# A change to a kernel

A Trainium2 kernel in raw Bass. Each change is traced through the code before it is run; then its result is given, and at the end why.

## The inputs

From the reference program:

~~~python
D_MODEL = 1024
BATCH = 1
SEQ = 256
DEPTH = 2
N_MIXERS = 4
D_FF = 2816
NORM_EPS = 1e-6
ROPE_THETA = 500000.0
ROPE_FRACTION = 4
BLOCK = 128
NEG_INF = -1e30
SWA_HEADS = 16
SWA_KV_HEADS = 2
SWA_HEAD_DIM = 64
SWA_WINDOW = 128
GDN_HEADS = 8
GDN_HEAD_DIM = 128
GDN_CONV = 4
GDN_CHUNK = 64
SSD_D_INNER = 2 * D_MODEL
SSD_HEAD_DIM = 64
SSD_HEADS = SSD_D_INNER // SSD_HEAD_DIM
SSD_GROUPS = 4
SSD_STATE = 128
SSD_CONV = 4
SSD_CHUNK = 128
DIL_PATTERN = ((128, 1), (512, 4), (2048, 16))
DIL_HEADS = 16
DIL_KV_HEADS = 4
DIL_HEAD_DIM = 64
kernel_name = "hybrid_interleaved_swa_gdn_ssd_dilated"
~~~

The reference program's inputs, by name, type and shape:

~~~text
x: float32 [1, 256, 1024]
positions: int32 [1, 256]
l0_norms: float32 [6, 1024]
l0_ffn_w_in: float32 [2, 1024, 5632]
l0_ffn_w_out: float32 [2, 2816, 1024]
a_w_in: float32 [1024, 1280]
a_b_in: float32 [1280]
a_sinks: float32 [16]
a_w_out: float32 [1024, 1024]
l1_norms: float32 [6, 1024]
l1_ffn_w_in: float32 [2, 1024, 5632]
l1_ffn_w_out: float32 [2, 2816, 1024]
b_w_in: float32 [1024, 4112]
b_conv_w: float32 [4, 3072]
b_A_log: float32 [8]
b_dt_bias: float32 [8]
b_norm: float32 [128]
b_w_out: float32 [1024, 1024]
l2_norms: float32 [6, 1024]
l2_ffn_w_in: float32 [2, 1024, 5632]
l2_ffn_w_out: float32 [2, 2816, 1024]
c_w_in: float32 [1024, 5152]
c_conv_w: float32 [4, 3072]
c_conv_b: float32 [3072]
c_dt_bias: float32 [32]
c_A_log: float32 [32]
c_D: float32 [32]
c_norm: float32 [2048]
c_w_out: float32 [2048, 1024]
l3_norms: float32 [6, 1024]
l3_ffn_w_in: float32 [2, 1024, 5632]
l3_ffn_w_out: float32 [2, 2816, 1024]
d_w_in: float32 [1024, 4608]
d_w_out: float32 [1024, 1024]
~~~

## The kernel

This version passes the check below. Parts that the changes do not touch are left out, as marked.

~~~python
from contextlib import ExitStack
import numpy as np
import concourse.bass as bass
from concourse import mybir
F32 = mybir.dt.float32
F32R = mybir.dt.float32r
I32 = mybir.dt.int32
ALU = mybir.AluOpType
ACT = mybir.ActivationFunctionType
AX = mybir.AxisListType
P = 128
D = 1024
KT = D // P
TT = 2
S = TT * P
# ... lines 16 to 23 left out
NH, KVH, DH = 16, 2, 64
GQ = NH // KVH
QC, QKVC = NH * DH, (NH + 2 * KVH) * DH
# ... lines 27 to 34 stand in the diff
TAPS = 4
KBANK = [3, 3, 4, 5]
DBANK = [3, 0, 4, 5]
NBANK = [3, 0, 4, 5]
QKBANK = [3, 6, 7, 3]
CT = 3 * GH
# ... lines 41 to 43 left out
COLS = 12 * KT + 1
TOP, LOW = slice(0, 64), slice(64, 128)
STAGES = ["ffn", "swa", "ffn", "ffn", "gdn", "ffn"]
UNITS = {"ffn": 3 * STEPS, "swa": 9, "gdn": 21}
INPUTS = {"ffn": 1, "swa": 2, "gdn": 2}
UBASE = [sum(UNITS[s] for s in STAGES[:n]) for n in range(len(STAGES) + 1)]
TBASE = [sum(INPUTS[s] for s in STAGES[:n]) for n in range(len(STAGES) + 1)]
OUT_INPUTS = [TBASE[n] + 1 for n, s in enumerate(STAGES) if s != "ffn"]
FFN_OF = {n: i for i, n in enumerate(n for n, s in enumerate(STAGES) if s == "ffn")}
COEF = [0.5, 1.0, 0.5, 0.5, 1.0, 0.5]
# ... lines 54 to 57 left out
PI_BELOW = 3.1415925
def build(nc, x, positions, l0_norms, l0_ffn_w_in, l0_ffn_w_out, a_w_in, a_b_in, a_sinks, a_w_out,
# ... lines 60 to 63 left out
    with ExitStack() as ctx:
        def sb(name, shape, dt=F32):
            return ctx.enter_context(nc.sbuf_tensor(name, shape, dt))
        def sem(name):
            return ctx.enter_context(nc.semaphore(name))
# ... lines 69 to 71 left out
        xh = sb("xT_high", [P, KT, S], F32R)
        xl = sb("xT_low", [P, KT, S], F32R)
        hTh = sb("hT_high", [P, 2, S], F32R)
        hTl = sb("hT_low", [P, 2, S], F32R)
        xs = sb("x_rows", [P, TT, D])
        xg = sb("x_gained", [P, TT, D])
# ... lines 78 to 80 left out
        gcol = sb("gain_cols", [P, COLS])
        arena = sb("mixer_arena", [P, 8 * 2048 + 1024])
        ident = sb("ident", [P, P])
# ... lines 84 to 94 left out
        nsink = sb("minus_sinks", [P, NH])
        nm = sb("minus_rowmax", [P, TT, NH])
        rl = sb("row_sums", [P, TT, NH])
        es = sb("exp_sink", [P, TT, NH])
# ... lines 99 to 110 left out
        PS = ctx.enter_context(nc.psum_tensor("banks", [P, 8, 512], F32))
        def view(at, *shape):
            n = int(np.prod(shape))
            v = arena[:, at:at + n]
            if len(shape) == 2:
                v = v.rearrange("p (a b) -> p a b", a=shape[0])
            if len(shape) == 3:
                v = v.rearrange("p (a b c) -> p a b c", a=shape[0], b=shape[1])
            return v
        sg = view(14336, TT, FC)
        gated = view(14336 + 512, TT, FC)
        tmp = view(16384, 2, 512)
        qkv = view(0, TT, QKVC)
# ... lines 124 to 131 stand in the diff
        rope = view(9984, 4, GQ * HALF)
        ang = view(10496, 4, TT * HALF)
        cwr = view(10752, P)
        cwr_free = view(10880, TT * HALF)
        gqT = view(0, GH, S)
        vb = view(2048, TT, D)
        khat = view(4096, TT, D)
        Wm = view(6144, 2 * GH, P)
        Tm = view(8192, 2 * GH, P)
        khT = view(10240, GH, S)
        zs = view(12288, TT, D)
        stage = view(14336, TT, 512)
        Dm = view(14336, 2, 512)
        cacc = view(15360, 4, S)
        NM = view(15360, 2, 512)
        rT = view(16384, 4, S)
        R1 = view(16384, 2, 512)
        vn1v = [view(8192 + 512 * hg, 512) for hg in range(NG)]
# ... lines 150 to 155 stand in the diff
        PTm = junk[:, :, :].rearrange("p t d -> p (t d)").rearrange("p (b n) -> p b n", b=4)
        x_in = [sem(f"x_in{t}") for t in range(TT)]
        const_in, out_done, x_out = sem("const_in"), sem("out_done"), sem("x_out")
# ... lines 159 to 169 left out
        xg_ready, xT_ps, xT_hi, xT_lo = sem("xg_ready"), sem("xT_psum"), sem("xT_hi"), sem("xT_lo")
# ... lines 171 to 175 left out
        dve_own, pool_own = sem("dve_own"), sem("pool_own")
        trig, angle_done, cw_ps, cw_done = sem("trig"), sem("angles"), sem("conv_w_psum"), sem("conv_w")
        sp_ready, qkv_ready, rope_ready = sem("swa_proj"), sem("qkv_ready"), sem("rope_ready")
# ... lines 179 to 184 stand in the diff
            sem("gate_arg"), sem("gate_exp"), sem("gate_u"), sem("gate_ln"), sem("g_ready"), sem("beta_ready"))
        gc_ps, gc_done, gdl, eg_done, ekd_done = (
            sem("gcum_psum"), sem("gcum_done"), sem("decay_left"), sem("exp_g"), sem("exp_left"))
# ... lines 188 to 206 left out
        def own(eng, s):
            n = [0]
            def link(ins, wait=True):
                n[0] += 1
                ins.then_inc(s, 1)
                if wait:
                    eng.wait_ge(s, n[0])
                return n[0]
# ... lines 215 to 221 left out
                eng.wait_ge(w_used, used)
        def order(ti, m):
# ... lines 224 to 229 stand in the diff
            return ap.unsqueeze(1).to_broadcast([P, n, ap.shape[1]])
        def heads(ap, n=HG):
            return ap.rearrange("p (h d) -> p h d", h=n)
        block = ctx.enter_context(nc.Block())
        @block.sync
        def _(sp):
# ... lines 236 to 252 left out
            def first_units(w):
# ... lines 254 to 261 left out
                sp.dma_start(xs[:, 1, :], x[0, P:S, :]).then_inc(x_in[1], 16)
# ... lines 263 to 291 left out
            for m in range(2 * TT):
                t, cols = m // 2, slice(m % 2 * 512, m % 2 * 512 + 512)
# ... lines 294 to 297 left out
        def _(pool):
# ... lines 299 to 333 left out
            def angles():
# ... lines 335 to 345 left out
                turns, step = ang[:, 2, :], cwr_free
                for i, quarter in enumerate((0.0, 0.25)):
# ... lines 348 to 358 left out
                    ins = pool.tensor_scalar(r, r, PI_BELOW, -PI_BELOW, ALU.min, ALU.max)
# ... lines 360 to 362 left out
            def parity():
                pool.wait_ge(ident_built, 1)
                pairs = ident[:].rearrange("p (c h) -> p h c", h=2)
                link(pool.memset(even[:], 0.0))
                for h in range(2):
                    n = P // 2
                    while n > 1:
                        n //= 2
                        src = pairs[:, h, :] if n == P // 4 else dprod[:, 0:2 * n]
                        ins = pool.tensor_tensor(dprod[:, 0:n], src[:, 0:n], src[:, n:2 * n], ALU.add)
# ... lines 373 to 376 left out
            def power(out, src, scale, shift, n, final=None):
                v = pwv[:, 0:n]
                link(pool.tensor_scalar(v, src, scale, shift, ALU.mult, ALU.add))
                ins = pool.tensor_tensor(out if final is None else v, v, mhalf[:, 0:n], ALU.pow)
                if final is not None:
                    link(ins)
                    ins = pool.tensor_scalar(out, v, final, None, ALU.mult)
# ... lines 384 to 395 left out
            def swa():
                pool.wait_ge(trig, 1)
                for g, (c0, nh) in enumerate([(QC, KVH), (0, GQ), (512, GQ)]):
                    for t in range(TT):
                        pool.wait_ge(qkv_ready, 2 * g + t + 1)
                        ins = rope_group(t, c0, nh)
                        if g == 0:
                            link(ins)
                            src = qkv[:, t, QC:QC + P].rearrange("p (k d) -> p k d", k=KVH)
                            for dup in range(2):
                                dst = kdup[:, t, :].rearrange("p (k u d) -> p k u d", k=KVH, u=2)[:, :, dup, :]
                                ins = pool.tensor_copy(dst, src)
                                if dup == 0:
                                    link(ins)
                        ins.then_inc(rope_ready, 1)
# ... lines 411 to 417 stand in the diff
                    pool.tensor_tensor(rl[:, :, hs], rl[:, :, hs], es[:, :, hs], ALU.add).then_inc(den_done, 1)
            sm = [small[:, i, :, :] for i in range(20)]
            def fl(i):
                return small[:, i, :, :].rearrange("p t h -> p (t h)")
            def gdn():
                b_, a_ = sm[0], sm[1]
                pool.wait_ge(ba_rows, 2)
                link(pool.tensor_tensor(a_, a_, rows(dtb[:], TT), ALU.add))
                link(pool.tensor_scalar(sm[2], a_, 0.0, -2.0, ALU.max, ALU.mult))
                pool.tensor_tensor(sm[2], a_, sm[2], ALU.add).then_inc(gate_arg, 1)
                pool.wait_ge(gate_exp, 3)
                link(pool.tensor_scalar(sm[4], sm[4], 1.0, None, ALU.add))
                pool.tensor_scalar(sm[5], sm[3], 1.0, None, ALU.add).then_inc(gate_u, 1)
                pool.wait_ge(gate_u, 1)
                link(pool.tensor_scalar(sm[6], sm[5], -1.0, None, ALU.add))
# ... lines 433 to 439 left out
                def decays():
                    pool.wait_ge(gc_done, 2)
                    pool.tensor_tensor(sm[10], sm[10], sm[9], ALU.subtract).then_inc(gdl, 1)
                def k_scale(c):
                    hs = slice((c - 1) * HG, c * HG)
                    pool.wait_ge(kss_done, 2 * c)
                    for t in range(TT):
                        power(small[:, 15, t, hs], small[:, 14, t, hs], 1.0, EPS, HG).then_inc(rk_done, 1)
# ... lines 448 to 453 left out
                def q_scale(c):
                    hs = slice((c - 3) * HG, (c - 2) * HG)
# ... lines 456 to 460 left out
                def g_mask(b):
                    hg, t = divmod(b, 2)
                    pool.tensor_tensor(Tm[:, 4 * b:4 * b + 4, :], rows(lowS[:], HG),
                                       bc(small[:, 8, t, hg * HG:hg * HG + HG], P), ALU.mult).then_inc(gm_done, 1)
# ... lines 465 to 490 left out
                def masked(q):
                    level, b = divmod(q, 4)
                    if q == 0:
                        pool.wait_ge(chan_done, 24)
                        pool.wait_ge(n_done, 4)
                    elif q >= 2:
                        pool.wait_ge(y_ps, q - 1)
                    pool.tensor_tensor(heads(NM[:, q % 2, :]), heads(Nm[:, b, :]), rows(lvl[:, level, :], HG),
                                       ALU.mult).then_inc(nm_ready, 1)
# ... lines 500 to 502 left out
                for m in range(2 * NG):
                    t, hg = divmod(m, NG)
                    hs = slice(hg * HG, hg * HG + HG)
# ... lines 506 to 532 left out
        def _(act):
# ... lines 534 to 536 left out
            act.dma_start(gain_raw[COLS - 1:COLS, :], b_norm.rearrange("(a p) -> a p", a=1)).then_inc(gain_cols_in, 16)
            def hi(u, c, n=UNIT):
# ... lines 539 to 544 left out
                act.activation(whi[:, c % 3, 0:n], raw[:, c % 3, 0:n], ACT.Copy).then_inc(w_hi, 1)
            def hi_half(u, c, k):
# ... lines 547 to 550 left out
                act.activation(whi[:, c % 3, at], raw[:, c % 3, at], ACT.Copy).then_inc(w_hi if k else half_hi, 1)
            def hi_loop(base, j, c):
                act.wait_ge(raw_in[c % 3], j * 32 + 32 * (base // 3 + c // 3 + 1))
                act.wait_ge(w_used, j * 3 + (base + c - SLOTS + 1))
                act.activation(whi[:, c % 3, :], raw[:, c % 3, :], ACT.Copy).then_inc(w_hi, 1)
# ... lines 556 to 564 left out
            def turned(ti, m):
                t, h = order(ti, m)
                act.wait_ge(xT_ps, 4 * ti + m + 1)
                if ti in TBASE:
                    n = TBASE.index(ti)
                    if n == 0:
# ... lines 571 to 582 stand in the diff
                act.wait_ge(xsq[t], n + 1)
                for h in range(2):
                    act.activation(junk[:, t, h * 512:h * 512 + 512], PS[:, 2 * t + h, :], ACT.Square,
                                   scale=1.0 / (32 * COEF[n]), accum_out=yss[:, t, h:h + 1]).then_inc(ysq, 1)
            def first_piece(k):
# ... lines 588 to 591 left out
                at = slice(k * 512, k * 512 + 512)
                act.activation(whi[:, 0, at], raw[:, 0, at], ACT.Copy).then_inc(first_hi if k < 3 else w_hi, 1)
            def second_piece(i):
# ... lines 595 to 599 left out
                act.activation(whi[:, 1, at], raw[:, 1, at], ACT.Copy).then_inc(w_hi if i else second_hi, 1)
# ... lines 601 to 631 left out
            def ffn(n):
                f, base = FFN_OF[n], UBASE[n]
                def silu(j, banks=HBANK):
                    for t in range(TT):
# ... lines 636 to 641 left out
                        act.activation(sg[:, t, :], PS[:, banks[t], 0:FC], ACT.Silu,
                                       scale=rstd[:, t:t + 1]).then_inc(silu_done, 1)
                def turn(j, high=hTh[:, :, :]):
                    act.wait_ge(hT_ps, j + (STEPS * f + 1))
                    act.activation(high.rearrange("p k s -> p (k s)"), PS[:, 6, :], ACT.Copy).then_inc(hT_hi, 1)
# ... lines 647 to 664 left out
                silu(j)
                turn(j, lasth)
                hi(base + 3 * j + 3, 3)
# ... lines 668 to 680 stand in the diff
                def sink_exp(kv):
                    act.wait_ge(snk_in, kv + 1)
                    v = es[:, :, kv * GQ:(kv + 1) * GQ]
                    act.activation(v, v, ACT.Exp).then_inc(es_done, 1)
                turn(0)
                turn(1)
                turn(2)
# ... lines 688 to 707 stand in the diff
                    hi(base + c, c)
            def gdn(n):
                base = UBASE[n]
# ... lines 711 to 714 left out
                def turn_k(e):
                    hg, t = divmod(e, 2)
                    act.wait_ge(kT_ps, e + 1)
                    act.activation(khT[:, hg * HG:hg * HG + HG, t * P:(t + 1) * P], heads(PS[:, KBANK[e], :]),
                                   ACT.Copy).then_inc(kT_done, 1)
                def rows_of(c, t):
# ... lines 721 to 723 left out
                    act.activation(stage[:, t, :], PS[:, chunk_bank(c, t), :], ACT.Copy,
                                   scale=rstd[:, t:t + 1]).then_inc(ch_evac, 1)
                def z_of(c, t):
                    tile_done(act, t, ch_ready, c, base + 2 * c + 1)
                    act.activation(zs[:, t, (c - 7) * 512:(c - 6) * 512], PS[:, chunk_bank(c, t), :],
                                   ACT.Silu, scale=rstd[:, t:t + 1]).then_inc(z_done, 1)
                def first_tap(c):
                    for i in range(4):
# ... lines 732 to 735 left out
                        act.activation(cacc[:, i, :], PS[:, 6 + i // 2, (i % 2) * S:(i % 2 + 1) * S], ACT.Copy,
                                       scale=cw[:, 3 * CT + tile:3 * CT + tile + 1]).then_inc(tap_done, 1)
# ... lines 738 to 751 left out
                def pack(b):
                    act.wait_ge(n_done, b + 1)
                    nm = heads(Nm[:, b, :])
# ... lines 755 to 831 left out
                for q in range(nq):
# ... lines 833 to 837 left out
                    else:
                        act.activation(Dm[LOW, q % 2, 0:256], PS[LOW, q % 2, 0:256], ACT.Copy).then_inc(y_cp, 1)
# ... lines 840 to 844 left out
                for hg in range(NG):
                    act.wait_ge(c3["s1p"], hg + 1)
                    act.activation(NM[:, hg, :], PS[:, 4 + hg, :], ACT.Copy).then_inc(c3["s1"], 1)
                def sumsq(t, hg, v):
                    for i in range(HG):
                        h = hg * HG + i
                        last = act.activation(osqv[t][:, h * P:(h + 1) * P], v[:, i * P:(i + 1) * P], ACT.Square,
                                              accum_out=small[:, 18, t, h:h + 1])
# ... lines 853 to 870 left out
        def _(pe):
# ... lines 872 to 875 left out
            def turn_x(ti, m):
                t, h = order(ti, m)
                src = xs
                if ti in OUT_INPUTS:
                    src = xg
                    pe.wait_ge(xg_ready, 4 * OUT_INPUTS.index(ti) + m + 1)
                elif ti == 0:
                    pe.wait_ge(x_in[t], 16)
                else:
                    pe.wait_ge(x_half, 4 * (TBASE.index(ti) - 1) + m + 1)
# ... lines 886 to 892 stand in the diff
                wh = whi[:, c % 3, 0:nk * ncol].rearrange("p (k n) -> p k n", k=nk)
                wl = wlo[:, c % 3, 0:nk * ncol].rearrange("p (k n) -> p k n", k=nk)
                for k in ks or range(nk):
                    tok = slice(t * P, (t + 1) * P)
                    last = mm3(bank, xh[:, k0 + k, tok], xl[:, k0 + k, tok], wh[:, k, :], wl[:, k, :],
                               start and k == 0, stop and k == nk - 1)
                return last
            def down(c, t, sh, sl, start, stop, ks=(0, 1), between=None):
                for k in ks:
                    tok = slice(t * P, (t + 1) * P)
                    for h in range(2):
                        cols = slice(k * D + h * 512, k * D + h * 512 + 512)
                        pe.matmul(PS[:, 2 * t + h, :], sh[:, k, tok], whi[:, c % 3, cols],
                                  start=start and k == 0, stop=False)
                        pe.matmul(PS[:, 2 * t + h, :], sh[:, k, tok], wlo[:, c % 3, cols], start=False, stop=False)
                    if between:
                        between()
                    for h in range(2):
                        cols = slice(k * D + h * 512, k * D + h * 512 + 512)
# ... lines 912 to 914 left out
            def begin(n):
# ... lines 916 to 921 left out
                pe.wait_ge(xT_lo, 4 * ti + 1)
# ... lines 923 to 925 left out
            def ffn(n):
# ... lines 927 to 948 left out
                def step(j, first):
# ... lines 950 to 995 left out
                down(1, 1, hTh, hTl, False, False).then_inc(w_used, 1)
# ... lines 997 to 999 left out
            def out_proj(n, c0, turned=False):
                base, ti = UBASE[n], TBASE[n] + 1
                def part(i, t, ks=(0, 1), between=None):
                    pe.wait_ge(xT_lo, 4 * ti + 2 * (i // 2) + t + 1)
# ... lines 1004 to 1012 left out
                pe.wait_ge(xg_ready, 4 * OUT_INPUTS.index(ti) + 4)
# ... lines 1014 to 1025 left out
            def swa(n):
                base, ti = UBASE[n], TBASE[n]
                vcol = QC + P
                def turn_q(e):
                    for i in range(2):
                        for t in range(TT):
                            pair = 2 * e - 2 + i
                            last = pe.transpose(PS[:, QBANK[e], i * S + t * P:i * S + (t + 1) * P],
                                                qkv[:, t, pair * P:(pair + 1) * P], ident[:])
                    last.then_inc(sT_ps, 1)
# ... lines 1036 to 1066 stand in the diff
                wide(0, 0, kvbank[0], 2 * P, KT, 0, True, False, range(4))
                pe.wait_ge(xT_lo, 4 * ti + 2)
                wide(0, 0, kvbank[0], 2 * P, KT, 0, False, True, range(4, KT)).then_inc(sp_ready, 1)
# ... lines 1070 to 1072 left out
                turn_x(ti, 2)
                wide(1, 0, PS[:, 0, :], 512, 4, 0, False, False, (2, 3))
                turn_x(ti, 3)
                pe.wait_ge(xT_lo, 4 * ti + 3)
                wide(0, 1, kvbank[1], 2 * P, KT, 0, True, False, range(4))
                pe.wait_ge(xT_lo, 4 * ti + 4)
# ... lines 1079 to 1085 left out
                pe.wait_ge(qkv_ready, 2)
                for t in range(TT):
                    last = wide(3, t, PS[:, Q2BANK[t], :], 512, 4, 0, True, False)
                last.then_inc(w_used, 1)
                pe.wait_ge(w_lo, base + 5)
                wide(4, 0, PS[:, Q2BANK[0], :], 512, 4, 4, False, False, (0, 1))
# ... lines 1092 to 1098 stand in the diff
                pe.transpose(PS[:, 3, 0:TAPS * CT], cwr[0:TAPS * CT, :],
                             ident[0:TAPS * CT, 0:TAPS * CT]).then_inc(cw_ps, 1)
                pe.wait_ge(rope_ready, 4)
# ... lines 1102 to 1130 stand in the diff
            def gdn(n):
                base, ti = UBASE[n], TBASE[n]
                g_flat = small[:, 8, :, :].rearrange("p t h -> p (t h)")
                def col(i):
                    return slice(i * P, (i + 1) * P)
                def four(bank, lhs, rhs, start=True):
                    for i in range(HG):
                        last = pe.matmul(PS[:, bank, col(i)], lhs(i), rhs(i), start=start, stop=True)
# ... lines 1139 to 1339 left out
                for hg in range(NG):
                    pe.wait_ge(c3["s1"], hg + 1)
                    four(6 + hg, lambda i: khT[:, hg * HG + i, P:S], lambda i: NM[:, hg, col(i)]).then_inc(c3["zp"], 1)
                for hg in range(NG):
                    four(hg, lambda i: gqT[:, hg * HG + i, P:S], lambda i: NM[:, hg, col(i)]).then_inc(c3["ap"], 1)
# ... lines 1345 to 1361 left out
        def _(dve):
            link = own(dve, dve_own)
            def lo(u, c):
# ... lines 1365 to 1367 left out
                dve.tensor_tensor(wlo[:, c % 3, :], raw[:, c % 3, :], whi[:, c % 3, :], ALU.subtract).then_inc(w_lo, 1)
            def lo_half(u, c, k):
                dve.wait_ge(w_hi, u + 1)
                at = slice(k * UNIT // 2, (k + 1) * UNIT // 2)
                ins = dve.tensor_tensor(wlo[:, c % 3, at], raw[:, c % 3, at], whi[:, c % 3, at], ALU.subtract)
                if k:
                    ins.then_inc(w_lo, 1)
            def turned(ti, m):
                t, h = order(ti, m)
                dve.wait_ge(xT_hi, 4 * ti + m + 1)
                if ti in TBASE:
                    n = TBASE.index(ti)
# ... lines 1380 to 1396 stand in the diff
                for h in range(2):
                    dve.wait_ge(ysq, 2 * (TT * n + t) + h + 1)
# ... lines 1399 to 1401 left out
            def update(n, t, done):
                made = weighted_y(n, t)
                dve.wait_ge(yrs_ready, TT * n + t + 1)
                for h in range(2):
                    cols = slice(h * 512, h * 512 + 512)
                    dve.wait_ge(dve_own, made[h])
                    dve.scalar_tensor_tensor(out=xs[:, t, cols], in0=tmp[:, h, :], scalar=yrs[:, t:t + 1],
                                             in1=xs[:, t, cols], op0=ALU.mult, op1=ALU.add).then_inc(done, 1)
# ... lines 1410 to 1428 left out
            def enter(n):
# ... lines 1430 to 1440 left out
                else:
                    dve.wait_ge(gain_cols_ps, 1)
                    dve.tensor_copy(gcol[:], PS[:, 5, 0:COLS]).then_inc(gain_cols_done, 1)
# ... lines 1444 to 1454 left out
                dve.tensor_tensor_reduce(out=junk[:, 1, :], in0=xs[:, 1, :], in1=xs[:, 1, :], scale=1.0 / D,
                                         scalar=0.0, op0=ALU.mult, op1=ALU.add,
                                         accum_out=xss[:, 1:2]).then_inc(xsq[1], 1)
                turned(ti, 3)
                lo(UBASE[n] + 2, 2)
            def ffn(n):
# ... lines 1461 to 1467 left out
                def turn(j, high=hTh[:, :, :], low=hTl[:, :, :]):
                    dve.wait_ge(hT_hi, j + (STEPS * f + 1))
                    flat = "p k s -> p (k s)"
                    dve.tensor_tensor(low.rearrange(flat), PS[:, 6, :], high.rearrange(flat),
                                      ALU.subtract).then_inc(hT_lo, 1)
# ... lines 1473 to 1484 left out
                mul(j)
                turn(j, lasth, lastl)
# ... lines 1487 to 1511 stand in the diff
                        dve.scalar_tensor_tensor(out=qkv[:, t, c0:c0 + nc_], in0=PS[:, bank(t), 0:nc_],
                                                 scalar=rstd[:, t:t + 1], in1=bias[:, c0:c0 + nc_],
                                                 op0=ALU.mult, op1=ALU.add).then_inc(qkv_ready, 1)
                dve.wait_ge(rstd_ready, n + 1)
                rows_out(0, lambda t: 4 + t, QC, QKVC - QC, base + 1)
                lo(base + 3, 3)
                lo(base + 4, 4)
                rows_out(1, lambda t: t, 0, 512, base + 3)
                lo(base + 5, 5)
# ... lines 1521 to 1546 stand in the diff
                    lo(base + c, c)
            def gdn(n):
                base = UBASE[n]
                def f(i):
                    return small[:, i, :, :]
                def part(c):
                    hg = (CHUNKS[c][0] % D) // 512
                    return slice(hg * HG, hg * HG + HG), slice(hg * 512, hg * 512 + 512)
                def square_sums(c):
                    hs, cols = part(c)
                    for t in range(TT):
                        dve.wait_ge(ksq, 2 * (c - 1) + t + 1)
                        dve.tensor_reduce(small[:, 14, t, hs], heads(junk[:, t, 0:512]), AX.X,
                                          ALU.add).then_inc(kss_done, 1)
                def k_rows(c):
                    hs, cols = part(c)
                    for t in range(TT):
                        dve.wait_ge(rk_done, 2 * (c - 1) + t + 1)
                        dve.tensor_tensor(heads(khat[:, t, cols]), heads(PS[:, 4 + t, :]),
                                          bc(small[:, 15, t, hs], GD), ALU.mult).then_inc(kh_done, 1)
                def q_sums(c):
                    hs, cols = part(c)
# ... lines 1569 to 1571 left out
                def conv(c):
                    for pair in range(2):
                        at = {}
                        for k in range(1, TAPS):
                            for i in (2 * pair, 2 * pair + 1):
                                if k == 1:
                                    dve.wait_ge(tap_done, 4 * (c - 1) + 2 * pair + 2)
# ... lines 1579 to 1582 left out
                                ins = dve.scalar_tensor_tensor(
                                    out=cacc[:, i, k:], in0=PS[:, 6 + i // 2, x0:x0 + S - k],
                                    scalar=cw[:, col:col + 1], in1=cacc[:, i, k:], op0=ALU.mult, op1=ALU.add)
                                if k == TAPS - 1:
                                    ins.then_inc(conv_done, 1)
                                else:
                                    at[i] = link(ins, wait=False)
# ... lines 1590 to 1709 left out
                def output(t, hg):
                    hs, cols = part_of(hg)
# ... lines 1712 to 1714 left out
                def new_values(t, hg, bank, dst, p_, done):
                    hs, cols = part_of(hg)
# ... lines 1717 to 1786 left out
~~~

## The check

Each version is built for the chip and then run in the instruction-level simulator with its race detector on. The run must end, and the outputs must be finite and agree with the reference within bounds. A version can fail by a data race, a semaphore race, a deadlock, NaN or inf, wrong values, a read of memory that it has not written, or a refusal by the build. The simulator fills memory that was never written with NaN and refuses most reads of bytes that still belong to an earlier tile.

## Change 1, to the kernel above

~~~diff
--- before.py
+++ after.py
@@ -27,8 +27,9 @@
 ROT = DH // 4
 HALF = ROT // 2
 NEG = -1e30
-QBANK = [6, 4, 2, 5, 7]
-Q2BANK = [5, 7]
+QBANK = [5, 4, 2, 0, 1]
+Q2BANK = [6, 7]
+SETS = (0, 4)
 GH, GD = 8, 128
 HG = 4
 NG = GH // HG
@@ -124,8 +125,8 @@
         kdup = view(2560, TT, 2 * P)
         kT = view(3072, KVH, S)
         qT = view(3584, NH // 2, S)
-        sc = view(5632, 2, 384)
-        pr = view(6400, 3, 384)
+        pr = view(5632, 5, 384)
+        mx = view(10240, TT, NH)
         pT = view(7552, 2, 384)
         bias = view(8320, QKVC)
         smask = view(9600, 384)
@@ -150,6 +151,8 @@
         a1v = [view(9216 + 512 * hg, 512) for hg in range(NG)]
         ov = [khat[:, 0, :], vb[:, 0, :]]
         osqv = [khat[:, 1, :], view(11264, D)]
+        flat_hT = hTh[:, :, :].rearrange("p k s -> p (k s)")
+        ident_r, mask_r = flat_hT[:, 0:P], flat_hT[:, P:512]
         lasth, lastl = xh[:, KT - 2:KT, :], xl[:, KT - 2:KT, :]
         baT = cacc[0:2 * GH, 0, :]
         Nm = xg[:, :, :].rearrange("p t d -> p (t d)").rearrange("p (b n) -> p b n", b=4)
@@ -179,6 +182,7 @@
         sT_ps, sT_done = sem("qkT_psum"), sem("qkT_done")
         s_ready, s_masked, p_ready = sem("scores_ready"), sem("scores_masked"), sem("probs_ready")
         pT_ps, pT_done, pv_done = sem("probsT_psum"), sem("probsT_done"), sem("pv_done")
+        mask_ready, group_out = sem("mask_ready"), sem("head_group_out")
         snk_in, es_done, den_done = sem("sink_arg"), sem("exp_sink_done"), sem("den_done")
         ba_cols, ba_ps, ba_rows = sem("ba_cols"), sem("ba_psum"), sem("ba_rows")
         gate_arg, gate_exp, gate_u, gate_ln, g_ready, beta_ready = (
@@ -224,6 +228,8 @@
             return (m % 2, m // 2) if ti in OUT_INPUTS else (m // 2, m % 2)
         def chunk_bank(c, t):
             return 4 + t if c == 1 else 2 + t if c == 2 else (2 * (c - 3) + t) % 3
+        def turn_bank(ti):
+            return 4 if ti == OUT_INPUTS[0] else 6
         def bc(ap, n):
             return ap.unsqueeze(2).to_broadcast([P, ap.shape[1], n])
         def rows(ap, n):
@@ -411,7 +417,7 @@
                         pool.wait_ge(rope_ready, 2 * g + t + 1)
                 for kv in range(KVH):
                     hs = slice(kv * GQ, (kv + 1) * GQ)
-                    pool.wait_ge(s_masked, 2 * GQ * (kv + 1))
+                    pool.wait_ge(s_masked, GQ // 2 * (kv + 1))
                     pool.tensor_tensor(es[:, :, hs], nm[:, :, hs], rows(sink[:, hs], TT), ALU.add
                                        ).then_inc(snk_in, 1)
                     pool.wait_ge(es_done, kv + 1)
@@ -571,12 +577,12 @@
                         act.wait_ge(gain_cols_done, 1)
                     for k in range(4):
                         col = 2 * KT * n + 4 * h + k
-                        last = act.activation(xh[:, 4 * h + k, t * P:(t + 1) * P], PS[:, 6 + h, k * P:(k + 1) * P],
+                        last = act.activation(xh[:, 4 * h + k, t * P:(t + 1) * P], PS[:, turn_bank(ti) + h, k * P:(k + 1) * P],
                                               ACT.Copy, scale=gcol[:, col:col + 1])
                     last.then_inc(xT_hi, 1)
                     return
                 scale = gcol[:, COLS - 1:COLS] if ti == OUT_INPUTS[1] else 1.0
-                act.activation(xh[:, 4 * h:4 * h + 4, t * P:(t + 1) * P], heads(PS[:, 6 + h, :]),
+                act.activation(xh[:, 4 * h:4 * h + 4, t * P:(t + 1) * P], heads(PS[:, turn_bank(ti) + h, :]),
                                ACT.Copy, scale=scale).then_inc(xT_hi, 1)
             def square_y(n, t):
                 tile_done(act, t, y_ready, n + 1, UBASE[n + 1])
@@ -668,13 +674,16 @@
             def swa(n):
                 base = UBASE[n]
                 hi(base + 3, 3)
+                act.activation(ident_r, ident[:], ACT.Copy)
+                act.activation(mask_r, smask, ACT.Copy).then_inc(mask_ready, 1)
                 hi(base + 4, 4)
                 hi(base + 5, 5)
                 hi(base + 6, 6)
                 def turn(e):
                     act.wait_ge(sT_ps, e + 1)
                     if e == 0:
-                        act.activation(kT.rearrange("p k s -> p (k s)"), PS[:, 6, :], ACT.Copy).then_inc(sT_done, 1)
+                        act.activation(kT.rearrange("p k s -> p (k s)"), PS[:, QBANK[0], :], ACT.Copy
+                                       ).then_inc(sT_done, 1)
                     else:
                         act.activation(qT[:, 2 * e - 2:2 * e, :].rearrange("p k s -> p (k s)"),
                                        PS[:, QBANK[e], :], ACT.Copy).then_inc(sT_done, 1)
@@ -688,20 +697,21 @@
                 for h in range(NH):
                     if h == 2:
                         hi(base + 7, 7)
-                    if h == GQ + 1:
+                    if h == GQ:
                         sink_exp(0)
-                    if h == 7:
+                    if h == 6:
                         turn(3)
                         turn(4)
-                    act.wait_ge(s_masked, 2 * h + 2)
-                    if h >= 3:
-                        act.wait_ge(pT_ps, h - 2)
-                    act.activation(pr[:, h % 3, 0:P], sc[:, h % 2, 0:P], ACT.Exp, scale=-1.0,
+                    act.wait_ge(s_masked, h // 2 + 1)
+                    if h >= 5:
+                        act.wait_ge(pT_ps, h - 4)
+                    bank = SETS[h // 2 % 2] + h % 2
+                    act.activation(pr[:, h % 5, 0:P], PS[:, bank, 0:P], ACT.Exp, scale=DH ** -0.5,
                                    bias=nm[:, 0, h:h + 1], accum_out=rl[:, 0, h:h + 1])
-                    act.activation(pr[:, h % 3, P:384], sc[:, h % 2, P:384], ACT.Exp, scale=-1.0,
+                    act.activation(pr[:, h % 5, P:384], PS[:, bank, P:384], ACT.Exp, scale=DH ** -0.5,
                                    bias=nm[:, 1, h:h + 1], accum_out=rl[:, 1, h:h + 1]).then_inc(p_ready, 1)
+                sink_exp(1)
                 turned(TBASE[n] + 1, 0)
-                sink_exp(1)
                 for m in range(1, 4):
                     turned(TBASE[n] + 1, m)
                 for c in range(8, 10):
@@ -886,7 +896,7 @@
                 if t:
                     pe.wait_ge(xT_lo, 4 * ti + (m if ti in OUT_INPUTS else m - 1))
                 for k in range(4):
-                    last = pe.transpose(PS[:, 6 + h, k * P:(k + 1) * P],
+                    last = pe.transpose(PS[:, turn_bank(ti) + h, k * P:(k + 1) * P],
                                         src[:, t, (4 * h + k) * P:(4 * h + k + 1) * P], ident[:])
                 last.then_inc(xT_ps, 1)
             def wide(c, t, bank, ncol, nk, k0, start, stop, ks=None):
@@ -1036,31 +1046,38 @@
                 def scores(pair):
                     kv = 2 * pair // GQ
                     pe.wait_ge(sT_done, (2 if pair < 2 else 3) if kv == 0 else 5)
-                    if pair:
-                        pe.wait_ge(s_masked, 4 * pair)
+                    if pair >= 2:
+                        pe.wait_ge(p_ready, 2 * pair - 2)
+                    bank = SETS[pair % 2]
+                    for b in range(2):
+                        pe.matmul(PS[:, bank + b, 0:384], ident_r, mask_r, start=True, stop=False)
                     halves = [(qT[po:po + DH, pair, :], kT[po:po + DH, kv, :]) for po in (0, DH)]
                     for b, (q, k) in enumerate(halves):
-                        pe.matmul(PS[:, b, 0:P], q[:, 0:P], k[:, 0:P], start=True, stop=True)
+                        pe.matmul(PS[:, bank + b, 0:P], q[:, 0:P], k[:, 0:P], start=False, stop=False)
                     for b, (q, k) in enumerate(halves):
-                        pe.matmul(PS[:, b, P:384], q[:, P:S], k, start=True, stop=True).then_inc(s_ready, 1)
+                        pe.matmul(PS[:, bank + b, P:384], q[:, P:S], k, start=False, stop=True).then_inc(s_ready, 1)
                 def turn_probs(g):
                     pe.wait_ge(p_ready, g + 1)
                     if g >= 2:
                         pe.wait_ge(pT_done, g - 1)
                     for i in range(3):
                         last = pe.transpose(PS[:, 2 + g % 2, i * P:(i + 1) * P],
-                                            pr[:, g % 3, i * P:(i + 1) * P], ident[:])
+                                            pr[:, g % 5, i * P:(i + 1) * P], ident[:])
                     last.then_inc(pT_ps, 1)
                 def weighted(g):
                     pe.wait_ge(pT_done, g + 1)
-                    if g == GQ:
-                        pe.wait_ge(sT_done, 5)
-                    kv = g // GQ
+                    if g == 0:
+                        pe.wait_ge(qkv_ready, 6)
+                    if g == 8:
+                        pe.wait_ge(group_out, 1)
+                    if g == 12:
+                        pe.wait_ge(xg_ready, 2)
+                    kv, bank = g // GQ, 6 + g // 4 % 2
                     v = slice(vcol + kv * DH, vcol + (kv + 1) * DH)
-                    at = slice((g % GQ) * DH, (g % GQ + 1) * DH)
-                    pe.matmul(PS[:, 4 + kv, at], pT[:, g % 2, 0:P], qkv[:, 0, v], start=True, stop=True)
-                    pe.matmul(PS[:, 6 + kv, at], pT[:, g % 2, P:2 * P], qkv[:, 0, v], start=True, stop=False)
-                    pe.matmul(PS[:, 6 + kv, at], pT[:, g % 2, 2 * P:384], qkv[:, 1, v],
+                    at = [slice(g % 4 * P + t * DH, g % 4 * P + t * DH + DH) for t in range(TT)]
+                    pe.matmul(PS[:, bank, at[0]], pT[:, g % 2, 0:P], qkv[:, 0, v], start=True, stop=True)
+                    pe.matmul(PS[:, bank, at[1]], pT[:, g % 2, P:2 * P], qkv[:, 0, v], start=True, stop=False)
+                    pe.matmul(PS[:, bank, at[1]], pT[:, g % 2, 2 * P:384], qkv[:, 1, v],
                               start=False, stop=True).then_inc(pv_done, 1)
                 kvbank = [PS[:, 4 + t, 0:2 * P] for t in range(TT)]
                 begin(n)
@@ -1092,7 +1109,7 @@
                 pe.wait_ge(rope_ready, 2)
                 for kv in range(KVH):
                     for t in range(TT):
-                        last = pe.transpose(PS[:, 6, kv * S + t * P:kv * S + (t + 1) * P],
+                        last = pe.transpose(PS[:, QBANK[0], kv * S + t * P:kv * S + (t + 1) * P],
                                             kdup[:, t, kv * P:(kv + 1) * P], ident[:])
                 last.then_inc(sT_ps, 1)
                 pe.wait_ge(const_in, 16 * 6)
@@ -1102,29 +1119,35 @@
                 turn_q(1)
                 turn_q(2)
                 wide(4, 0, PS[:, Q2BANK[0], :], 512, 4, 4, False, True, (2, 3)).then_inc(sp_ready, 1)
+                pe.wait_ge(qkv_ready, 4)
+                pe.wait_ge(mask_ready, 1)
+                scores(0)
                 wide(4, 1, PS[:, Q2BANK[1], :], 512, 4, 4, False, False, (0, 1))
-                pe.wait_ge(qkv_ready, 4)
-                scores(0)
+                scores(1)
                 wide(4, 1, PS[:, Q2BANK[1], :], 512, 4, 4, False, True, (2, 3)).then_inc(w_used, 1)
                 pe.wait_ge(cw_done, 1)
-                for pair in range(1, NH // 2 + 1):
-                    if pair < NH // 2:
+                pairs = NH // 2
+                for pair in range(2, pairs + 2):
+                    g = 2 * pair - 4
+                    if pair < pairs and pair != 4:
                         scores(pair)
+                    turn_probs(g)
+                    if g:
+                        weighted(g - 1)
+                    turn_probs(g + 1)
+                    if pair == pairs + 1:
+                        pe.wait_ge(xg_ready, 4 * OUT_INPUTS.index(ti + 1) + 2)
+                        turn_x(ti + 1, 0)
+                    weighted(g)
                     if pair == 3:
                         pe.wait_ge(qkv_ready, 6)
                         pe.wait_ge(rope_ready, 6)
+                        pe.wait_ge(p_ready, 6)
                         turn_q(3)
                         turn_q(4)
-                    g = 2 * pair - 2
-                    turn_probs(g)
-                    if g:
-                        weighted(g - 1)
-                    if pair == NH // 2:
-                        pe.wait_ge(xg_ready, 4 * OUT_INPUTS.index(ti + 1) + 2)
-                        turn_x(ti + 1, 0)
-                    turn_probs(g + 1)
-                    weighted(g)
-                    if pair == NH // 2:
+                    if pair == 4:
+                        scores(pair)
+                    if pair == pairs + 1:
                         turn_x(ti + 1, 1)
                 weighted(NH - 1)
                 out_proj(n, 5, True)
@@ -1380,17 +1403,17 @@
                     for k in range(4):
                         col = 2 * KT * n + 4 * h + k
                         at = (slice(None), 4 * h + k, slice(t * P, (t + 1) * P))
-                        last = dve.scalar_tensor_tensor(out=xl[at], in0=PS[:, 6 + h, k * P:(k + 1) * P],
+                        last = dve.scalar_tensor_tensor(out=xl[at], in0=PS[:, turn_bank(ti) + h, k * P:(k + 1) * P],
                                                         scalar=gcol[:, col:col + 1], in1=xh[at],
                                                         op0=ALU.mult, op1=ALU.subtract)
                     last.then_inc(xT_lo, 1)
                     return
                 at = (slice(None), slice(4 * h, 4 * h + 4), slice(t * P, (t + 1) * P))
                 if ti == OUT_INPUTS[1]:
-                    dve.scalar_tensor_tensor(out=xl[at], in0=heads(PS[:, 6 + h, :]), scalar=gcol[:, COLS - 1:COLS],
+                    dve.scalar_tensor_tensor(out=xl[at], in0=heads(PS[:, turn_bank(ti) + h, :]), scalar=gcol[:, COLS - 1:COLS],
                                              in1=xh[at], op0=ALU.mult, op1=ALU.subtract).then_inc(xT_lo, 1)
                     return
-                dve.tensor_tensor(xl[at], heads(PS[:, 6 + h, :]), xh[at], ALU.subtract).then_inc(xT_lo, 1)
+                dve.tensor_tensor(xl[at], heads(PS[:, turn_bank(ti) + h, :]), xh[at], ALU.subtract).then_inc(xT_lo, 1)
             def weighted_y(n, t):
                 dve.wait_ge(gain_in[n % 2], 16 * (n // 2 + 1))
                 made = []
@@ -1487,25 +1510,29 @@
                 lo(base + 3 * j + 3, 3)
             def swa(n):
                 base = UBASE[n]
-                scale = -DH ** -0.5
-                def masked(h):
-                    dve.wait_ge(s_ready, h + 1)
-                    if h >= 2:
-                        dve.wait_ge(p_ready, h - 1)
+                def masked(pair):
+                    dve.wait_ge(s_ready, 2 * pair + 2)
+                    bank, hs = SETS[pair % 2], slice(2 * pair, 2 * pair + 2)
                     for t, cols in enumerate((slice(0, P), slice(P, 384))):
-                        dve.tensor_tensor_reduce(out=sc[:, h % 2, cols], in0=PS[:, h % 2, cols],
-                                                 in1=smask[:, cols], scale=scale, scalar=nsink[:, h:h + 1],
-                                                 op0=ALU.add, op1=ALU.min,
-                                                 accum_out=nm[:, t, h:h + 1]).then_inc(s_masked, 1)
-                def normed(kv):
-                    hs = slice(kv * GQ, (kv + 1) * GQ)
-                    dve.wait_ge(den_done, kv + 1)
-                    link(dve.reciprocal(es[:, :, hs], rl[:, :, hs]))
-                    dve.wait_ge(pv_done, GQ * (kv + 1))
+                        link(dve.tensor_reduce(mx[:, t, hs], PS[:, bank:bank + 2, cols], AX.X, ALU.max))
+                    dve.scalar_tensor_tensor(out=nm[:, :, hs], in0=mx[:, :, hs], scalar=-DH ** -0.5,
+                                             in1=rows(nsink[:, hs], TT), op0=ALU.mult, op1=ALU.min
+                                             ).then_inc(s_masked, 1)
+                def normed(group):
+                    hs = slice(4 * group, 4 * group + 4)
+                    dve.wait_ge(den_done, group // 2 + 1)
+                    if group % 2 == 0:
+                        kv = slice(4 * group, 4 * group + GQ)
+                        link(dve.reciprocal(es[:, :, kv], rl[:, :, kv]))
+                    dve.wait_ge(pv_done, 4 * group + 4)
                     for t in range(TT):
-                        dve.tensor_tensor(heads(xg[:, t, kv * 512:kv * 512 + 512], GQ),
-                                          heads(PS[:, 4 + 2 * t + kv, :], GQ), bc(es[:, t, hs], DH), ALU.mult
-                                          ).then_inc(xg_ready, 1)
+                        ins = dve.tensor_tensor(heads(xg[:, t, group * 256:group * 256 + 256]),
+                                                heads(PS[:, 6 + group % 2, :])[:, :, t * DH:t * DH + DH],
+                                                bc(es[:, t, hs], DH), ALU.mult)
+                        if group % 2:
+                            ins.then_inc(xg_ready, 1)
+                    if group % 2 == 0:
+                        ins.then_inc(group_out, 1)
                 def rows_out(g, bank, c0, nc_, used, tiles=range(TT)):
                     for t in tiles:
                         tile_done(dve, t, sp_ready, g + 1, used)
@@ -1521,26 +1548,26 @@
                 dve.wait_ge(cw_ps, 1)
                 dve.tensor_copy(cw[:], PS[:, 3, 0:TAPS * CT]).then_inc(cw_done, 1)
                 lo(base + 6, 6)
+                rows_out(2, lambda t: Q2BANK[t], 512, 512, base + 5, (0,))
                 masked(0)
-                rows_out(2, lambda t: Q2BANK[t], 512, 512, base + 5, (0,))
                 masked(1)
-                for step in range(2, NH + 2):
-                    if step < NH:
-                        masked(step)
-                    if step == 2:
-                        rows_out(2, lambda t: Q2BANK[t], 512, 512, base + 5, (1,))
-                    g = step - 2
-                    if g >= 0:
+                rows_out(2, lambda t: Q2BANK[t], 512, 512, base + 5, (1,))
+                for pair in range(2, NH // 2 + 2):
+                    if pair < NH // 2 and pair != 4:
+                        masked(pair)
+                    for g in (2 * pair - 4, 2 * pair - 3):
                         dve.wait_ge(pT_ps, g + 1)
                         dve.tensor_copy(pT[:, g % 2, :], PS[:, 2 + g % 2, 0:384]).then_inc(pT_done, 1)
-                    if step in (5, 6):
-                        lo_half(base + 7, 7, step - 5)
-                    if step == GQ + 4:
-                        normed(0)
-                    if step == NH:
-                        turned(TBASE[n] + 1, 0)
+                    if pair == 4:
+                        masked(pair)
+                    if pair in (3, 4):
+                        lo_half(base + 7, 7, pair - 3)
+                    if pair in (5, 6):
+                        normed(pair - 5)
+                turned(TBASE[n] + 1, 0)
+                normed(2)
                 turned(TBASE[n] + 1, 1)
-                normed(1)
+                normed(3)
                 turned(TBASE[n] + 1, 2)
                 turned(TBASE[n] + 1, 3)
                 for c in range(8, 10):
~~~

### Trace

1. The diff, hunk by hunk.
- `QBANK` becomes `[5,4,2,0,1]`, `Q2BANK` becomes `[6,7]`, and `SETS=(0,4)` is new.
- `sc` goes, `pr` grows to 5 slots at 5632, and `mx` sits at 10240.
- `ident_r` and `mask_r` are views on `hTh`. Semaphores `mask_ready` and `group_out` are new.
- `turn_bank(ti)` gives banks 4,5 for `OUT_INPUTS[0]`, else 6,7. It is used in `turned` (both engines) and `turn_x`.
- Pool waits on `s_masked` per pair.
- ACT makes `ident_r` and `mask_r`, moves `sink_exp`, moves turns 3 and 4 to h=6, and reads the scores from PSUM.
- PE puts the mask in by a matmul, changes the score banks, packs the weighted outputs into banks 6,7 and reorders the loop.
- DVE changes `masked(pair)` to two reductions plus one combine, makes `normed` run per four heads, and reorders its loop.

2. Arena. `qT` is 3584+8*256=5632. `pr` is 5632+5*384=7552, where `pT` starts; `pT` ends at 8320, where `bias` starts. `bias` ends at 9600 and `smask` at 9984. With HALF=8 and GQ=8, `rope` is 4*64 and ends at 10240. `mx` takes 32 floats to 10272, and `ang` starts at 10496. `khT` also covers 10240, but it belongs to the later gdn stage. The printed views do not overlap within swa.

3. Is `hTh` free when ACT writes `ident_r`? The write follows `hi(base+3,3)`. That call's wait lines are left out, but the `hi_loop` form is `w_used >= u-SLOTS+1`, so base+1. That count comes from PE's first swa unit, after every `down(..., hTh, ...)` of the ffn. PE matmuls complete in order. The next write is `turn` in the following ffn, behind `hT_ps`, which PE raises after scores(7). Sizes: 128+384=512 columns, half of `flat_hT`'s per-partition data at most. The views are in bounds.

4. Who writes `smask` before ACT's new read? The writer's lines are left out. The old DVE reader came after `cw_ps`, and PE raises that after `const_in` 96. ACT now reads earlier, with no printed wait of its own. ACT does inherit, through `w_used` base+1, PE's `xT_lo` waits. Through those it inherits DVE's `update(0)`, which waited on Pool's `yrs_ready`. DVE also reads `bias` in `rows_out(0)` ahead of `cw_ps`, so an earlier wait for at least that constant exists out of sight. This place stays open but shows no fault.

5. Does the mask arithmetic hold? `start=True` on `[0:384]` of each bank sets the bits. Then 0:128 and 128:384 are added with `start=False`. As the Trainium skill's PSUM page states, `first_mm` clears the whole bank's bits; there is just one per bank here, before both adds. The identity times the mask gives 0 or about -1e30, and 0*-1e30 is 0, so no NaN. The columns 0:P never get `stop=True`, though a later matmul in the same bank does. The same skill page says `last_mm` has no effect on hardware. F32R operands come from ACT writes into an F32R tensor, both sides alike.

6. `masked(pair)`: `mx[:, t, hs]` is [P,2] from `PS[:, bank:bank+2, cols]`, and each reduction is linked with a wait. The combine is min(-0.125*max, nsink), the old `nm`. Exp now uses scale +0.125 on the raw score plus `nm`, equal to the old expression. Masked entries give exp(-1.25e29)=0. The operands of the combine are all [P,2,2].

7. Early banks. K and V use banks 4,5 and leave by `qkv_ready` 2, which precedes the `kdup` transposes into 5 and `turn_q(1)` into 4. `wide(3,t)` goes to 6,7 after `xT_lo` 4*ti+4, so the x transposes there have been read. scores(0) uses 0,1 after `qkv_ready` 4. scores(1) uses 4,5 after `sT_done` 2, so ACT has read `kT` from 5 and turn 1 from 4. scores(2) waits for `sT_done` 3, which frees bank 2 for `turn_probs(0)`. `cw_done` frees bank 3.

8. Score reuse. scores(p) for p>=2 waits `p_ready` 2p-2, that is, heads through 2p-3, pair p-2. DVE's read came before ACT's through `s_masked`. At pair 3, `turn_q(3)` and `turn_q(4)` overwrite banks 0,1 after `p_ready` 6, so heads 4,5 are out. scores(4) then waits for `sT_done` 5. Closed by that wait.

9. Can the h=6 turns deadlock? ACT stops before head 6 for `sT_ps` 4, having raised `p_ready` 6. PE at pair 3 needs `p_ready` 3, 4 and 6 and `pT_done` 1, 2 and 3. DVE at pair 3 does `masked(3)` (scores(3) needs `p_ready` 4), copies 2 and 3, and `lo_half`, which needs `hi(7)`, issued at h=2. PE reaches `turn_q(4)` and ACT resumes. At pair 4, PE runs turn 4, weighted 3, turn 5, weighted 4, then scores(4); DVE copies 4 and 5 before `masked(4)`. The orders match.

10. `pr` slot h%5: head 5 waits `pT_ps` 1 and head 15 waits 11, the transposes of heads 0 and 10. For `pT`, copy 2 waits `pT_ps` 3, issued after weighted(0). Copy 3 waits for turn 3, after weighted(1). Copy 15 waits for turn 15, after weighted(13). TensorE completes matmuls in program order, so the reads are over.

11. Weighted outputs. Heads 0-3 use bank 6, 4-7 bank 7, 8-11 bank 6, 12-15 bank 7. Weighted(0) waits `qkv_ready` 6, so Q2 is out of both. Weighted(8) waits `group_out` 1 (`normed(0)`), and weighted(12) waits `xg_ready` 2 (`normed(1)`). Columns are g%4*128+t*64, matching `heads(PS)[:, :, t*DH:...]` at [P,4,64]. The start for `at[1]` is followed at once by its accumulate, so no other start clears its bits in between.

12. Progress of `normed`. `normed(0)` at pair 5 needs `den_done` 1 and `pv_done` 4. Pool needs `s_masked` 4 and `es_done` 1; ACT gives the latter at h=8 before asking for masked(4). `normed(1)` at pair 6 needs `pv_done` 8, and weighted(7) precedes turn 9 on PE. No cycle. Weighted(12) comes at PE pair 8, later.

13. Does Pool's add see complete `rl`? It waits only `es_done`. `sink_exp(0)` now sits right after head 7 and `sink_exp(1)` right after head 15. ScalarE's queue is strict FIFO according to the skill's PSUM page, and the increment is on the last ACT instruction. The guard has less distance than before; no reversed order appears.

14. Tail. PE at pair 9: turn 14, weighted 13, turn 15, `xg_ready` 2, `turn_x(2,0)` into bank 4. Heads 14 and 15 are out by `p_ready` 16. DVE copies 15, takes turned 0, `normed(2)` (`pv_done` 12), turned 1, then `normed(3)`. `turn_x(2,1)` reuses bank 4 after `xT_lo` 4ti+1. Weighted 15 follows, giving `pv_done` 16. Then `xg_ready` 3 and 4 release m=2 and 3 in bank 5. DVE reads banks 6 and 7 only when PE has left them. Column half 0 covers groups 0 and 1, as `xg_ready` 2 promises. The rest of `out_proj` is left out.

15. Weighing. No certain fault is found. The riskiest new access is ACT's read of `smask` in step 4: the chain through `w_used` to Pool's `yrs_ready` supports it, but the `smask` writer is unseen. Next come the unstopped 0:P columns and the reuse of banks 0,1 by `turn_q(3)` and `turn_q(4)`, which `pe.wait_ge(p_ready, 6)` closes. The forecast is a pass.

Verdict before the run: it passes the check (chance of passing: 77 in 100).

### Result

The version passed the check.

## Why change 1 passed

A near version deadlocked:

~~~text
DeadlockException: Deadlock detected!
simulate(): machine quiescent with 35 timeline(s) still parked — deadlock:
  core 0 I-1077: parked on SemWait { wait: SyncWait { sync_type: semaphore, id: 154, ant_name: Some("scores_masked"), wait_mode: sem_ge_imm, wait_value: Some(5), wait_reg: None }, receive_overhead_ns: 4 }
  core 0 I-148: parked on SemWait { wait: SyncWait { sync_type: semaphore, id: 114, ant_name: Some("w_lo"), wait_mode: sem_ge_imm, wait_value: Some(41), wait_reg: None }, receive_overhead_ns: 0 }
[cut]
~~~

From that version to this one:

~~~diff
--- before.py
+++ after.py
@@ -1554,9 +1554,11 @@
                 rows_out(2, lambda t: Q2BANK[t], 512, 512, base + 5, (1,))
                 for pair in range(2, NH // 2 + 2):
-                    if pair < NH // 2:
+                    if pair < NH // 2 and pair != 4:
                         masked(pair)
                     for g in (2 * pair - 4, 2 * pair - 3):
                         dve.wait_ge(pT_ps, g + 1)
                         dve.tensor_copy(pT[:, g % 2, :], PS[:, 2 + g % 2, 0:384]).then_inc(pT_done, 1)
+                    if pair == 4:
+                        masked(pair)
                     if pair in (3, 4):
                         lo_half(base + 7, 7, pair - 3)
~~~

`scores(4)` writes banks 0 and 1, which `turn_q(3)` and `turn_q(4)` fill at the end of pair 3, so PE issues it late. In pair 4 the PE order is `turn_probs(4)`, `weighted(3)`, `turn_probs(5)`, `weighted(4)`, `scores(4)`. `weighted(4)` waits for `pT_done` 5, which is DVE's copy for head 4. `masked(4)` waits for `s_ready` 10, which only `scores(4)` supplies.

The near version ran `masked(4)` before copies 4 and 5. DVE waited for `scores(4)`, and PE, in front of it, waited for DVE's copy. Four pairs had been masked, so `s_masked` stood at 4. The message shows I-1077 parked on `scores_masked` at 5. That fits ACT at head 8, whose wait is `h // 2 + 1` = 5. The printed part does not name the DVE/PE pair, so that cycle comes from the code; the `w_lo` 41 waiter is likely only downstream.

Here `if pair < NH // 2 and pair != 4:` skips the early call, and `if pair == 4:` places `masked(pair)` after both copies. Copy 4 raises `pT_done` to 5, `weighted(4)` runs, `scores(4)` follows, and `s_ready` reaches 10. The rule, from the code, is that an engine's in-order stream must not wait for work that stands behind a wait on its own later instruction.

The trace in hindsight. Step 9 decided it: it set PE's pair 4 order against DVE's copies 4 and 5 before `masked(4)`, exactly the lines that differ from the near version.

Step 3 is false in "half of `flat_hT`'s per-partition data at most": `hTh` holds 2*256 = 512 elements per partition, and 128+384 = 512 covers all of them. The views still fit.

Steps 3 and 4 rested on left-out lines: the wait inside `hi` and the writer of `smask`. The detector found no race on `smask` or `hTh`, and the output agreed with the reference, which settles for the simulator the mask matmul with its unstopped `0:P` columns. It proves nothing about the chip.

To carry over. When one iteration of a software-pipelined loop issues its producer late on one engine, write out both engines' orders for that iteration and check that the consumer's wait moved behind every operation the producer's engine still needs.
